# A change to a kernel

A Trainium2 kernel in Tile. Each change is traced through the code before it is run; then its result is given, and at the end why.

## The inputs

From the reference program:

~~~python
D_MODEL = 2048
BATCH = 1
SEQ = 256
DEPTH = 1
GRID_W = 64
GM_GROUPS = 8
GM_HEAD = 128
GM_WIDTH = GM_GROUPS * GM_HEAD
CHUNK = 128
NA_HEADS = 16
NA_HEAD_DIM = 64
NA_WIDTH = NA_HEADS * NA_HEAD_DIM
NA_KR = 8
NA_KC = 16
N_BRANCH = 2
IN_COLS = 2 * GM_WIDTH + 3 * NA_WIDTH + N_BRANCH * D_MODEL
D_FF = 5504
CONV_W = 3
RMS_EPS = 1e-6
LN_EPS = 1e-5
NEG_INF = -1e30
kernel_name = "hybrid_gmlp_natten_convffn_encoder"
_drawn_inputs = setup_inputs
def setup_inputs(seed: int = 0) -> dict:
    key = jax.random.key(seed)
    ks = jax.random.split(key, 17)
    f32 = jnp.float32
    n = lambda k, s: jax.random.normal(k, s, f32)
    return {
        "x": n(ks[0], (BATCH, SEQ, D_MODEL)),
        "norm_mix": 1.0 + 0.1 * n(ks[1], (DEPTH, D_MODEL)),
        "w_in": n(ks[2], (DEPTH, D_MODEL, IN_COLS)) * D_MODEL ** -0.5,
        "gm_ln_g": 1.0 + 0.1 * n(ks[3], (DEPTH, GM_WIDTH)),
        "gm_ln_b": 0.01 * n(ks[4], (DEPTH, GM_WIDTH)),
        "gm_w_s": n(ks[5], (DEPTH, GM_GROUPS, CHUNK, CHUNK)) * CHUNK ** -0.5,
        "gm_b_s": 1.0 + 0.1 * n(ks[6], (DEPTH, GM_GROUPS, CHUNK)),
        "na_rpb": 0.5 * n(ks[7], (DEPTH, NA_HEADS, 2 * NA_KR - 1, 2 * NA_KC - 1)),
        "w_branch": n(ks[8], (DEPTH, GM_WIDTH + NA_WIDTH, D_MODEL)) * GM_WIDTH ** -0.5,
        "w_out": n(ks[9], (DEPTH, D_MODEL, D_MODEL)) * D_MODEL ** -0.5,
        "norm_ffn": 1.0 + 0.1 * n(ks[10], (DEPTH, D_MODEL)),
        "w_up": n(ks[11], (DEPTH, D_MODEL, 2 * D_FF)) * D_MODEL ** -0.5,
        "conv_k": n(ks[12], (DEPTH, CONV_W, 2 * D_FF)) * CONV_W ** -0.5,
        "conv_b": 0.01 * n(ks[13], (DEPTH, 2 * D_FF)),
        "w_down": n(ks[14], (DEPTH, D_FF, D_MODEL)) * D_FF ** -0.5,
        "norm_final": 1.0 + 0.1 * n(ks[15], (D_MODEL,)),
    }
def setup_inputs(seed=0):
    import zlib
    import numpy as np
    out = dict(_drawn_inputs(seed))
    spreads = {}
    factors = {'gm_ln_b': 8.0, 'conv_b': 8.0}
    for name, (base, spread) in spreads.items():
        noise = np.random.default_rng([zlib.crc32(name.encode()), seed]).standard_normal(out[name].shape)
        drawn = base * np.exp(spread * noise) if base else spread * noise
        out[name] = __import__('jax').numpy.asarray(drawn.astype(out[name].dtype))
    for name, factor in factors.items():
        out[name] = (out[name] * factor).astype(out[name].dtype)
    return out
~~~

## The kernel

This version passes the check below. Parts that the changes do not touch are left out, as marked.

~~~python
from contextlib import ExitStack
import concourse.bass as bass
import concourse.tile as tile
from concourse import mybir
from concourse._compat import with_exitstack
from concourse.masks import make_identity
F32 = mybir.dt.float32
F32R = mybir.dt.float32r
AF = mybir.ActivationFunctionType
OP = mybir.AluOpType
AX = mybir.AxisListType
PSUM = bass.MemoryType.PSUM
T = 256
D = 2048
NT = T // 128
KD = D // 128
GMW = 1024
GMG = 8
HEADS = 16
NAW = 1024
DFF = 5504
NF = DFF // 128
IN_COLS = 2 * GMW + 3 * NAW + 2 * D
U0, V0, Q0, K0, VA0, GA0, GB0 = 0, 1024, 2048, 3072, 4096, 5120, 7168
RPB_R, RPB_C = 15, 31
NEG = -1e30
ROWS = T // 64
NBLK = 4
WIN = 32
WIN0 = (0, 8, 24, 32)
UNION = 40
HPG = 4
RUN = (ROWS - 1) * RPB_C + WIN
RMS_EPS = 1e-6
LN_EPS = 1e-5
LOAD_AHEAD = 7
SPLIT_AHEAD = 3
WAKE = (9, 8)
V_QUADS, V_ORDER = ((5, 6), (0, 1, 6, 7, 8, 9, 10, 11, 12, 13, 2, 3, 4, 5, 14, 15))
VA_QUADS, VA_ORDER = ((2, 4, 6), (6, 7, 0, 1, 2, 3, 10, 11, 4, 5, 14, 15, 12, 13, 8, 9))
X_TURN = ((0, 0), (3, 1), (1, 2), (4, 2), (5, 3), (2, 4), (6, 6), (7, 9))
SPLIT_TO = (3, 4, 4, 7, 8, 8, 11, 12, 12)
STATS_AT, NORM_AT, LN_AT, WS_AT, LATE_AT, ATTN_AT = (7, 15, 31, 31, 33, 2)
LOAD_WS, LOAD_LN, LOAD_LATE = (13, (21, 16, 17), 14)
GELU_AT = (21, 18)
X_SUMS = ((1, 3, 4), (2, 6, 9), (6, 18, 19))
GATE_PAIRS = (2, 4, 6)
GATE_QUADS = ((2, 4, 6), (1, 3, 5))
GATE_ORDER = (tuple(range(16)), (0, 1, 4, 5, 2, 3, 8, 9, 6, 7, 12, 13, 10, 11, 14, 15))
OUT_PAIRS = (3, 5)
OUT_QUADS = ((3, 5), (1, 3))
# ... lines 52 to 58 stand in the diff
    nc = tc.nc
    ctx.enter_context(tc.manual_schedule())
    def pool(name, side="left", bufs=1, space=None):
        kw = {} if space is None else {"space": space}
        st = ExitStack()
        p = st.enter_context(tc.tile_pool(name=name, bufs=bufs, side=side, reuse_waits="tile", **kw))
        return p, st
    def keep(name, side="left", bufs=1, space=None):
        p, st = pool(name, side, bufs, space)
        ctx.push(st)
        return p
    psum = keep("psum", bufs=8, space=PSUM)
    const = keep("const")
    wpool = keep("weights")
    tmp = keep("tmp")
    hpool = keep("hT")
    ypool, y_st = pool("yT", "right")
    junk = tmp.tile([128, 512], F32, name="junk")
    def bank():
        return psum.tile([128, 512], F32, name="bank")
    pieces = []
    def plan(src, row0, nk, blocks):
        first = len(pieces)
        for k in range(0, nk, 2):
            pieces.append((src, row0 + k * 128, min(2, nk - k), blocks, 128 * src.shape[-1]))
        return first
    def plan_wide(src, row0, order, c0):
        first = len(pieces)
        for k in order:
            pieces.append((src, row0 + k * 128, 2, (c0, 512, 1, 0), 512))
        return first
    raw, split_t = {}, {}
    whole, units = {}, {}
# ... lines 92 to 94 left out
    def load_to(n):
        while n_loaded[0] < min(n, len(pieces)):
# ... lines 97 to 101 left out
            src, r0, kn, (c0, cn, nb, cs), step = pieces[i]
            w = wpool.tile([128, 2, 512], F32, name="wraw", bufs=LOAD_AHEAD)
            ld = src.shape[-1]
            if i == 0:
                for k in range(kn):
                    nc.sync.dma_start(w[:, k, :cn], src[r0:r0 + 128, c0 + k * step:c0 + k * step + cn])
            elif nb == 1:
                nc.sync.dma_start(
                    w[:, :kn, :cn],
                    bass.AP(tensor=src.tensor, offset=src.offset + r0 * ld + c0,
                            ap=[[ld, 128], [step, kn], [1, cn]]))
            else:
                for b in range(nb):
                    nc.sync.dma_start(
                        w[:, :kn, b * cn:(b + 1) * cn],
                        bass.AP(tensor=src.tensor, offset=src.offset + r0 * ld + c0 + b * cs,
# ... lines 118 to 121 left out
    def split_to(n):
        while n_split[0] < min(n, len(pieces)):
            i = n_split[0]
            n_split[0] += 1
            src, r0, kn, (c0, cn, nb, cs), step = pieces[i]
            w = raw.pop(i)
# ... lines 128 to 146 left out
    def at(i, f):
        tasks.setdefault(i, []).append(f)
    cur = [0]
    def run_tasks(i):
        while tasks.get(i):
            tasks[i].pop(0)()
    def begin(i):
        cur[0] = i
# ... lines 155 to 164 left out
    def natural(src, row0, nk, c0, cn, acts, done):
        n0 = plan(src, row0, nk, (c0, cn, 1, 0))
        return ("nat", n0, nk, cn, acts, done)
    def stationary(src, row0, nk, c0, cn, nb, cs, acts, done):
        n0 = plan(src, row0, nk, (c0, cn, nb, cs))
        return ("ws", n0, nk, cn * nb, acts, done)
    def spread_products(g, ps, i, h, l):
        kind, n0, nk, m, acts, done = g
        k0 = 2 * (i - n0)
        def high(k):
            for b, p in enumerate(ps):
                nc.tensor.matmul(p, h[:, k - k0, b * 128:(b + 1) * 128], acts(k), start=k == 0, stop=k == nk - 1)
        def low(k):
            for b, p in enumerate(ps):
                nc.tensor.matmul(p[:, :T], l[:, k - k0, b * 128:(b + 1) * 128], acts(k)[:, 0, :],
# ... lines 180 to 185 left out
        if len(lows) == 4 or last:
            while lows:
                lows.pop(0)()
        if last:
            high(nk - 1)
    def products(g, ps, i, b, h, l):
        kind, n0, nk, m, acts, done = g
        k0 = 2 * (i - n0)
        for kk in range(min(2, nk - k0)):
            k = k0 + kk
            a = acts(k)
            st, sp = k == 0, k == nk - 1
            p = ps[b][:, :m]
            xh = a[:, 0, b * 128:(b + 1) * 128]
            xl = a[:, 1, b * 128:(b + 1) * 128]
            nc.tensor.matmul(p, xh, h[:, kk, :m], start=st, stop=False)
            nc.tensor.matmul(p, xl, h[:, kk, :m], start=False, stop=False)
            nc.tensor.matmul(p, xh, l[:, kk, :m], start=False, stop=sp)
    lows = []
    def run_group(g, by_block=0):
        kind, n0, nk, m, acts, done = g
        nblk = NT if kind == "nat" else m // 128
        n1 = n0 + (nk + 1) // 2
        ps = None
        for i in range(n0, n1 - by_block):
            begin(i)
            h, l = split_t.pop(i)
            if ps is None:
                ps = [bank() for _ in range(nblk)]
            if kind == "ws":
                spread_products(g, ps, i, h, l)
                continue
            for b in range(nblk):
                products(g, ps, i, b, h, l)
        if not by_block:
            done(ps, n1)
            return
        for b in range(nblk):
            for i in range(n1 - by_block, n1):
                if b == 0:
# ... lines 226 to 232 stand in the diff
            i = n0 + 2 * q
# ... lines 234 to 248 stand in the diff
        at(j, lambda: act_sums_split(box, room, name))
    def triple(p, x, h, l, st, sp):
        xh, xl = x
# ... lines 252 to 290 stand in the diff
        P = C = None
        def x_of(k, t):
            a = acts(k)
            return a[:, 0, t * 128:(t + 1) * 128], a[:, 1, t * 128:(t + 1) * 128]
        def plain(i, t, c):
            h, l = split_t[i]
            triple(C[t][c], x_of(order[i - n0], t), h[:, c], l[:, c], i == n0, i == n1 - 1)
        for i in range(n0, n1 - tail):
            begin(i)
            q, r = divmod(i - n0, 2)
            if C is None:
                c = [bank() for _ in range(4)]
                C = [c[:2], c[2:]]
            if q not in quads:
                for t, c in ((0, 0), (0, 1), (1, 0), (1, 1)) if i > 1 else ((0, 0), (1, 0), (0, 1), (1, 1)):
                    plain(i, t, c)
                split_t.pop(i)
                continue
            st, sp = q == quads[0], q == quads[-1]
            k, k1 = order[2 * q:2 * q + 2]
            if r == 0:
                if st:
                    P = [bank() for _ in range(4)]
                (h0, l0), (h1, l1) = split_t[i], split_t[i + 1]
                triple(P[0], x_of(k, 0), h0[:, 0], l0[:, 0], st, sp)
                triple(C[0][0], x_of(k1, 0), h1[:, 0], l1[:, 0], False, False)
                triple(C[0][1], boxes[q]["acts"]["s"][3], h1[:, 1], l1[:, 1], False, False)
                split_t.pop(i)
# ... lines 319 to 327 stand in the diff
        if not tail:
            done[1](C, n1)
            return
        for t in range(NT):
            for c in range(2):
                for i in range(n1 - tail, n1):
                    if t == 0 and c == 0:
                        begin(i)
                    plain(i, t, c)
                done[1](C, t, c)
    def finish_tasks():
        i = cur[0] + 1
        while any(tasks.values()):
            run_tasks(i)
            i += 1
    ident = const.tile([128, 128], F32)
    make_identity(nc, ident)
    xin, xin_st = pool("xin")
    xs = xin.tile([128, NT, D], F32)
    def load_x(c0, n):
        nc.sync.dma_start(xs[:, :, c0:c0 + n],
                          bass.AP(tensor=x.tensor, offset=x.offset + c0, ap=[[D, 128], [128 * D, NT], [1, n]]))
    def rows(src, off, n):
        return bass.AP(tensor=src.tensor, offset=src.offset + off, ap=[[128, n], [1, 128]])
    def vec_T(name, src, off, n, dst, queue=None):
        t = xin.tile([n, 128], F32, name=name)
        def load():
            (queue or nc.sync).dma_start(t, rows(src, off, n))
        def go():
            p = bank()
            nc.tensor.transpose(p[:, :n], t, ident[:n, :n])
            nc.vector.tensor_copy(dst, p[:, :n])
        return load, go
    gmix = const.tile([128, KD], F32)
    gffn = const.tile([128, KD], F32)
    ck = const.tile([128, 4, 2 * NF], F32)
# ... lines 364 to 366 left out
    def load_ws():
        nc.sync.dma_start(ws_raw, bass.AP(tensor=w_s.tensor, offset=w_s.offset,
# ... lines 369 to 379 left out
    late = [vec_T("gf_rows", norm_ffn, 0, KD, gffn)]
    for j in range(3):
        late.append(vec_T(f"ck_rows{j}", conv_k, j * 2 * DFF, 2 * NF, ck[:, j, :]))
    late.append(vec_T("cb_rows", conv_b, 0, 2 * NF, ck[:, 3, :]))
# ... lines 384 to 404 left out
    def split_pair(p, dsts, gs):
        for kk in range(2):
            nc.scalar.activation(dsts[kk][:, 0, :], p[:, kk * T:(kk + 1) * T], AF.Copy,
                                 scale=1.0 if gs is None else gs[:, kk:kk + 1])
        for kk in range(2):
            hi, lo, v = dsts[kk][:, 0, :].bitcast(F32), dsts[kk][:, 1, :], p[:, kk * T:(kk + 1) * T]
            if gs is None:
                nc.vector.tensor_sub(lo, v, hi)
            else:
                nc.vector.scalar_tensor_tensor(lo, v, gs[:, kk:kk + 1], hi, op0=OP.mult, op1=OP.subtract)
    def split_plain(p, dst):
        nc.scalar.activation(dst[:, 0, :], p, AF.Copy)
        nc.vector.tensor_sub(dst[:, 1, :], p, dst[:, 0, :].bitcast(F32))
    def new_pair(p, name):
        t = p.tile([128, 2, 2, T], F32R, name=name)
        pair_of[p, name] = t
        return [t[:, kk] for kk in range(2)]
    xT, pair_of = [], {}
    for c in range(KD // 2):
        xT += new_pair(hpool, f"h{c}")
    x_pairs = [pair_of[hpool, f"h{c}"] for c in range(KD // 2)]
    def x_chunk(c):
        p = bank()
        for kk in range(2):
            k = c * 2 + kk
            for t in range(NT):
                nc.tensor.transpose(p[:, kk * T + t * 128:kk * T + (t + 1) * 128],
                                    xs[:, t, k * 128:(k + 1) * 128], ident)
        split_pair(p, xT[2 * c:2 * c + 2], gmix[:, 2 * c:2 * c + 2])
    yT = []
    first_rooms = ("t13", "t24", "h13", "h24", "l13", "l24", "s0", "s1", "s2")
    def first_room(name, dt):
        return ypool.tile([128, 2, 512], dt, name=f"y{first_rooms.index('t13' if name == 'f' else name)}")
    def open_y():
        for k in range(KD // 2):
            yT.extend(new_pair(ypool, f"y{k}"))
        ypool.tile([128, Y_GAP // 4], F32, name="gap")
    groups = []
    st1 = {}
    gm_pool = {}
    def post_sums(P, x, spare):
# ... lines 446 to 459 stand in the diff
            gm_pool["v4"] = [[v[t][:, c * 512:(c + 1) * 512] for c in range(2)] for t in range(NT)]
            post_sums(P, gm_pool["v4"], junk)
        at(i + 1, go)
    def ev_v(ps, i):
        add_sums(ps, gm_pool["v4"])
        su = gm_pool["sum"] = const.tile([128, NT], F32, name="vsum")
        def gelu(t):
            v = gm_pool["v"][t]
            nc.scalar.activation(v, v, AF.Gelu_apprx_tanh, scale=st1["r"][:, t:t + 1], accum_out=su[:, t:t + 1])
        for t in range(NT):
            at(GELU_AT[t], lambda t=t: gelu(t))
        at(LN_AT, ln_stats)
    def ln_stats():
        i = cur[0]
        nm = const.tile([128, NT], F32, name="nmu")
        s2 = const.tile([128, NT], F32, name="vs2")
        s4 = const.tile([128, NT, 2], F32, name="vs4")
        nr = const.tile([128, NT], F32, name="nmr")
        su = gm_pool["sum"]
        nc.vector.tensor_scalar(nm, su, -1.0 / GMW, None, op0=OP.mult)
        box = {}
        def squares(t):
            for c in range(2):
                nc.scalar.activation(junk, gm_pool["v"][t][:, c * 512:(c + 1) * 512], AF.Square,
                                     bias=nm[:, t:t + 1], accum_out=s4[:, t, c:c + 1])
        def scale():
            nc.vector.tensor_add(s2, s4[:, :, 0], s4[:, :, 1])
            box["r"] = rstd("ln", s2, GMW, LN_EPS)
            nc.vector.tensor_mul(nr, nm, box["r"])
        def normal(t):
            v = gm_pool["v"][t]
            nc.scalar.activation(v, v, AF.Identity, scale=box["r"][:, t:t + 1], bias=nr[:, t:t + 1])
# ... lines 492 to 501 left out
    def ev_u(j):
        def done(ps, i):
# ... lines 504 to 506 left out
            us = combine(ps)
# ... lines 508 to 515 left out
        return done
    def combine(ps):
        outs = []
        bs = []
        for p in ps:
# ... lines 521 to 526 left out
    def mix(g):
# ... lines 528 to 535 left out
        split_plain(y, yT[g])
    at_pool = {}
    def ev_va_sums(P, i):
        def go():
            va = at_pool["va"] = [first_room(n, F32) for n in ("t13", "t24")]
            at_pool["va4"] = [[v[:, c] for c in range(2)] for v in va]
            post_sums(P, at_pool["va4"], junk)
        at(i + 1, go)
    def ev_va(ps, i):
        add_sums(ps, at_pool["va4"])
# ... lines 546 to 549 left out
        def windows(r):
            for b in range(NBLK):
                c0 = (r % 2) * 64 + WIN0[b]
                nc.gpsimd.dma_start(at_pool["v"][r * WIN:(r + 1) * WIN, b, :],
                                    va[r // 2][c0:c0 + WIN].rearrange("p a b -> p (a b)"))
# ... lines 555 to 562 left out
    def ev_qk(j):
        def done(ps, i):
            a = combine(ps)
            rows_of = (slice(0, 64), slice(64, 128))
            def spread(b):
# ... lines 568 to 573 left out
                for s in range(2):
                    own, oth = rows_of[s], rows_of[1 - s]
                    qs = A.tile([128, T], F32R, name=f"qs{s}")
                    ks = A.tile([128, T], F32R, name=f"ks{s}")
                    nc.scalar.activation(packed(qs[own]), in_blocks(q[own]), AF.Copy)
                    nc.scalar.activation(ks[own], k[own], AF.Copy)
                    nc.scalar.activation(ks[oth], k[own], AF.Copy)
                    nc.vector.tensor_sub(packed(qs[oth]), in_blocks(q[own]), packed(qs[own]).bitcast(F32))
                    nc.vector.tensor_sub(KL[s][own], k[own], ks[own].bitcast(F32))
# ... lines 583 to 588 left out
        return done
    def bias_start(i, g):
        A = at_pool["p"]
        runs = []
        def load(b, r):
# ... lines 594 to 596 left out
            nc.gpsimd.dma_start(
                runs[t][half * 64 + r:half * 64 + 64:ROWS, :, :RUN],
                bass.AP(tensor=rpb.tensor,
                        offset=rpb.offset + (g * HPG * RPB_R + ROWS + r) * RPB_C + WIN0[b] - 16 * b,
                        ap=[[1, 16], [RPB_R * RPB_C, HPG], [1, RUN]]))
        def keep_window(b):
            t, half = divmod(b, 2)
            own = slice(half * 64, (half + 1) * 64)
            bias = at_pool["bias", g][own, t]
            low = {0: 7, NBLK - 1: 23}.get(b, 15)
            high = {0: 22, NBLK - 1: 38}.get(b, 30)
# ... lines 608 to 610 left out
            def select(dst, src, n, side):
                sign, base, k0, k1 = side
                nc.gpsimd.affine_select(out=dst[:, :, k0:k1], in_=src[:, :, k0:k1] if src is dst else src,
                                        pattern=[[0, n], [4 * sign, k1 - k0]], compare_op=OP.is_ge, fill=NEG,
                                        base=base + 4 * sign * k0, channel_multiplier=sign)
            for h in range(HPG):
                run = runs[t][own, h]
                select(bias[:, h].rearrange("p (i k) -> p i k", k=WIN),
                       bass.AP(tensor=run.tensor, offset=run.offset, ap=[run.ap[0], [RPB_C, ROWS], [1, WIN]]),
# ... lines 620 to 631 left out
    def attend(hp, i):
        A = at_pool["p"]
        box = {}
        def scores():
            Q, K, KL = at_pool.pop(("qk", hp))
            pp = [bank() for _ in range(2)]
            for s in range(2):
                for t in range(NT):
                    o = pp[s][:, t * ROWS * UNION:(t + 1) * ROWS * UNION].rearrange("p (r c) -> p r c", r=ROWS)
                    c, k0 = slice(t * 128, (t + 1) * 128), WIN0[2 * t]
                    for n, k in enumerate((K[s], KL[s])):
# ... lines 643 to 646 left out
            for s in range(2):
                for half in range(2):
                    own = slice(half * 64, (half + 1) * 64)
                    v = pp[s][own, :NT * ROWS * UNION].rearrange("p (t r c) -> p t r c", t=NT, c=UNION)
                    nc.vector.scalar_tensor_tensor(
                        sc[own, s].rearrange("p t (r c) -> p t r c", c=WIN), v[:, :, :, half * 8:half * 8 + WIN], 0.125,
                        bias[own, :, (2 * hp + s) % HPG].rearrange("p t (r c) -> p t r c", c=WIN),
# ... lines 654 to 657 left out
            box.update(p=sc, mx=mx, sm=sm)
            if hp % 2 and hp < HEADS // 2 - 1:
                bias_start(cur[0] + 1, hp // 2 + 1)
        def soft():
            sc, mx, sm = box["p"], box["mx"], box["sm"]
# ... lines 663 to 667 left out
        def weigh():
            sc, sm = box["p"], box["sm"]
# ... lines 670 to 672 left out
        def turn():
            sc = box["p"]
# ... lines 675 to 681 left out
            box["pT"] = pT
        def apply():
            pT = box["pT"]
# ... lines 685 to 691 left out
            at_pool["done"] = at_pool.get("done", 0) + 1
# ... lines 693 to 698 left out
        at(i + 5, turn)
# ... lines 700 to 703 left out
    def ev_gate(br, j):
        def done(ps, i):
# ... lines 706 to 708 left out
            for t in range(NT):
                nc.scalar.activation(g[:, t, :], ps[t], AF.Sigmoid, scale=st1["r"][:, t:t + 1])
        return done
    def ev_gate_sums(br):
        def done(P, i):
            def go():
                gate_tile(br)
                mg["x", br] = [[mg["t", br][:, t, c * 512:(c + 1) * 512] for c in range(2)] for t in range(NT)]
                post_sums(P, mg["x", br], junk)
            at(i + 1, go)
        return done
    def ev_gate_wide(br):
        def done(ps, i):
            g = mg["t", br]
            add_sums(ps, mg["x", br])
# ... lines 724 to 729 left out
        return done
    def ev_branch(br, j):
        def done(ps, i):
            g = mg[br, j]
            for t in range(NT):
                nc.vector.tensor_mul(g[:, t, :], ps[t], g[:, t, :])
            if br == 1:
                for t in range(NT):
                    nc.vector.tensor_add(g[:, t, :], g[:, t, :], mg[0, j][:, t, :])
                at(i + 2, lambda: turn_m(j))
        return done
    def open_m(half):
        p, mg["m_st", half] = pool(f"mT{half}")
        for c in range(half * 4, half * 4 + 4):
            mg["mT"] += new_pair(p, f"m{c}")
            mg["pairs"].append(pair_of[p, f"m{c}"])
    mg["mT"], mg["pairs"] = [], []
    def turn_m(j):
        if j == 2:
            open_m(1)
        g = mg[1, j]
        for k2 in range(2):
            p = bank()
            for kk in range(2):
                c = k2 * 2 + kk
                for t in range(NT):
                    nc.tensor.transpose(p[:, kk * T + t * 128:kk * T + (t + 1) * 128],
                                        g[:, t, c * 128:(c + 1) * 128], ident)
            k = j * 4 + k2 * 2
            split_pair(p, mg["mT"][k:k + 2], None)
    rs = {}
    def ev_sums(j, room):
        def done(P, i):
            x2 = rs["x2"]
            p1, p5, p6, p7 = P
            x11, x12, x21, x22 = (x2[:, t, c * 512:(c + 1) * 512] for t in range(2) for c in (j, j + 1))
            m = {}
            def first_half():
                ab, cd = room("t13", F32), room("t24", F32)
# ... lines 769 to 782 stand in the diff
    def load_residual(j):
        nc.gpsimd.dma_start(rs["x2"][:, :, j * 512:(j + 1) * 512],
                            bass.AP(tensor=x.tensor, offset=x.offset + j * 512,
                                    ap=[[D, 128], [128 * D, NT], [1, 512]]))
    def ev_out(g):
        def done(ps, i):
            x2 = rs["x2"]
            for t in range(NT):
                for c in range(2):
                    v = x2[:, t, (2 * g + c) * 512:(2 * g + c + 1) * 512]
                    nc.vector.tensor_add(v, ps[t][c], v)
            def squares(j):
                for t in range(NT):
                    nc.scalar.activation(junk, x2[:, t, j * 512:(j + 1) * 512], AF.Square,
                                         accum_out=rs["ss"][:, t, j:j + 1])
            for c in range(2):
                at(i + TURN_X2[g] + c, lambda j=2 * g + c: turn_x2(j))
                at(i + 3 + c, lambda j=2 * g + c: squares(j))
            if g == 1:
                at(i + 5, norm2)
        return done
    def norm2():
        s = const.tile([128, NT], F32, name="ss2")
        nc.vector.tensor_reduce(s, rs["ss"], axis=AX.X, op=OP.add)
        r = rstd("n2", s, D, RMS_EPS)
        at(cur[0] + 3, lambda: rs.__setitem__("rb", bcast_cols(r)))
    def turn_x2(j):
        x2 = rs["x2"]
        for k2 in range(2):
            p = bank()
            for kk in range(2):
                c = j * 4 + k2 * 2 + kk
                for t in range(NT):
                    nc.tensor.transpose(p[:, kk * T + t * 128:kk * T + (t + 1) * 128],
                                        x2[:, t, c * 128:(c + 1) * 128], ident)
            k = j * 4 + k2 * 2
            rs["h", k], rs["h", k + 1] = new_pair(hpool, f"h{k // 2}")
            split_pair(p, (rs["h", k], rs["h", k + 1]), gffn[:, k:k + 2])
    ff = {}
    def ev_up(f0, nb):
# ... lines 823 to 828 stand in the diff
                u = tmp.tile([128, T], F32, name="ta", bufs=6)
                nc.vector.tensor_add(u, p[:, :T], t)
                a.append(u)
            def conv(b):
                c = []
                for u, ch in ((a[b], f0 + b), (a[n + b], NF + f0 + b)):
                    nc.vector.tensor_mul(u, u, rs["rb"])
                    v = ff["p"].tile([128, T], F32, name="tc", bufs=4)
                    nc.scalar.activation(v, u, AF.Identity, scale=ck[:, 1, ch:ch + 1], bias=ck[:, 3, ch:ch + 1])
                    c.append((u, v, ch))
                for u, v, ch in c:
                    nc.vector.scalar_tensor_tensor(v[:, 1:], u[:, :T - 1], ck[:, 0, ch:ch + 1], v[:, 1:],
                                                   op0=OP.mult, op1=OP.add)
                    nc.vector.scalar_tensor_tensor(v[:, :T - 1], u[:, 1:], ck[:, 2, ch:ch + 1], v[:, :T - 1],
                                                   op0=OP.mult, op1=OP.add)
                at(cur[0] + 1, lambda: gate(b, c[0][1], c[1][1]))
            def gate(b, g, v):
# ... lines 846 to 851 stand in the diff
        return done
    fin = {}
    def add_down(p, t, j):
        x2 = rs["x2"]
        c = slice(j * 512, (j + 1) * 512)
        nc.vector.tensor_add(x2[:, t, c], p, x2[:, t, c])
    def square_columns(t, j):
        nc.scalar.activation(junk, rs["x2"][:, t, j * 512:(j + 1) * 512], AF.Square,
                             accum_out=fin["ss"][:, t, j:j + 1])
    def scale_columns(t, j):
        c = rs["x2"][:, t, j * 512:(j + 1) * 512]
        nc.vector.tensor_mul(c, c, fin["g", j])
    def ev_down(ps, i):
        for j in range(2):
            for t in range(NT):
                add_down(ps[t][j], t, j)
        def squares(j):
            for t in range(NT):
                square_columns(t, j)
        def columns(j):
            for t in range(NT):
                scale_columns(t, j)
            fin["load"]()
        for j in range(2):
            at(i + 2 + j, lambda j=j: squares(j))
            at(i + 4 + j, lambda j=j: columns(j))
    def finish_start():
        fin["part"] = const.tile([128, NT], F32, name="part")
        nc.vector.tensor_reduce(fin["part"], fin["ss"][:, :, 0:2], axis=AX.X, op=OP.add)
        nc.vector.tensor_scalar(fin["part"], fin["part"], 1.0 / D, RMS_EPS, op0=OP.mult, op1=OP.add)
    def finish(ps, t, c):
        x2 = rs["x2"]
        add_down(ps[t][c], t, 2 + c)
# ... lines 885 to 913 left out
                (nc.scalar if n == 3 else nc.sync).dma_start(out[0, t * 128:(t + 1) * 128, cuts[n]:cuts[n + 1]],
                                                             x2[:, t, cuts[n]:cuts[n + 1]])
        if t:
            write()
        else:
            fin["out"] = write
    w_in2 = w_in[0]
    w_br, w_o, w_u, w_d = w_branch[0], w_out[0], w_up[0], w_down[0]
    xt = lambda k: xT[k]
    s_room = {}
    def sums_room(name, dt):
        return s_room["p"].tile([128, 2, 512], dt, name=name)
    def odd_room(name, dt):
        return s_room["odd"].tile([128, 2, 512], dt, name=name)
    first_sums = {2 * q: {} for q, _, _ in X_SUMS}
    g_v = wide(w_in2, 0, V_ORDER, V0, xt, V_QUADS, first_room, (ev_v_sums, ev_v), first_sums,
               odd_room)
    g_va = wide(w_in2, 0, VA_ORDER, VA0, xt, VA_QUADS, first_room, (ev_va_sums, ev_va), first_sums)
    for n, (q, i, j) in enumerate(X_SUMS):
        sum_acts_at(i, j, first_sums[2 * q], lambda q=q: x_pairs[q],
                    lambda name, dt, i=i: first_room("s2" if name == "f" and i < 9 else name, dt), f"s{n}")
    g_u = [stationary(w_in2, 0, KD, U0 + j * 512, 512, 1, 0, xt, ev_u(j)) for j in range(2)]
    def g_qk(j):
        return stationary(w_in2, 0, KD, Q0 + j * 256, 256, 2, K0 - Q0, xt, ev_qk(j))
    def g_gate(br, j):
        return natural(w_in2, 0, KD, (GA0, GB0)[br] + j * 512, 512, xt, ev_gate(br, j))
    def g_branch(br, j):
        return natural(w_br, br * 1024, 8, j * 512, 512, lambda k: yT[br * 8 + k], ev_branch(br, j))
    g_at = [g_qk(0), g_gate(0, 0), g_qk(1), g_gate(1, 0), g_qk(2), g_gate(0, 1), g_qk(3), g_gate(1, 1),
            g_branch(0, 0), g_branch(0, 1)]
    g_m = [g_branch(1, 0), g_branch(1, 1)]
    x_sums, m_sums = ({2 * q: {} for q in qs} for qs in (GATE_PAIRS, OUT_PAIRS))
    g_gw = [wide(w_in2, 0, GATE_ORDER[br], (GA0, GB0)[br] + 1024, xt, GATE_QUADS[br], sums_room,
# ... lines 947 to 953 stand in the diff
    for n, q in enumerate(OUT_PAIRS):
        i = g_o[0][1] + 3 + 3 * n
        sum_acts_at(i, i + 1, m_sums[2 * q], lambda q=q: mg["pairs"][q], sums_room, f"s{n}")
    g_up = []
# ... lines 958 to 968 stand in the diff
    at(0, lambda: x_chunk(0))
    at(0, lambda: first["rest"]())
    at(0, lambda: keep_awake(WAKE[1]))
    for c, i in X_TURN[1:]:
        at(i, lambda c=c: x_chunk(c))
    xsq = const.tile([128, NT, 4], F32)
    def x_stats(c, t):
        nc.scalar.activation(junk, xs[:, t, c * 512:(c + 1) * 512], AF.Square, accum_out=xsq[:, t, c:c + 1])
    def x_norm():
        s = const.tile([128, NT], F32, name="ss1")
        nc.vector.tensor_reduce(s, xsq, axis=AX.X, op=OP.add)
        r = rstd("n1", s, D, RMS_EPS)
        st1["r"] = r
    for n in range(8):
        at(STATS_AT + n, lambda n=n: x_stats(*divmod(n, 2)))
    at(NORM_AT, x_norm)
    at(LATE_AT, lambda: st1.__setitem__("rb", bcast_cols(st1["r"])))
    G, G_st = pool("gmlp", "right")
    gm_pool["p"] = G
    gm_pool["wsT"] = G.tile([128, GMG, 128], F32, name="wsT")
    gm_pool["g"] = G.tile([128, GMW], F32, name="lng")
    gm_pool["b"] = G.tile([128, GMW], F32, name="lnb")
    gm_pool["bs"] = G.tile([128, GMG, 128], F32, name="bsb")
    preload[LOAD_WS] = [load_ws]
    for n, (dst, src) in enumerate(((gm_pool["g"], ln_g), (gm_pool["b"], ln_b),
                                    (gm_pool["bs"].rearrange("p a b -> p (a b)"), b_s))):
        preload[LOAD_LN[n]] = [lambda dst=dst, src=src: nc.sync.dma_start(
            dst, bass.AP(tensor=src.tensor, offset=src.offset, ap=[[0, 128], [1, GMW]]))]
    def turn_ws(h):
        p = bank()
        for g in range(4):
            nc.tensor.transpose(p[:, g * 128:(g + 1) * 128], ws_raw[:, h * 4 + g, :], ident)
# ... lines 1001 to 1003 left out
    preload[LOAD_LATE] = [ld for ld, _ in late]
    for n, (_, f) in enumerate(late):
        at(LATE_AT + n // 2, f)
    def open_attn():
        xin_st.close()
        A, at_pool["st"] = pool("attn")
# ... lines 1010 to 1016 left out
    s_room["odd"], odd_st = pool("odd")
# ... lines 1018 to 1023 left out
    G_st.close()
    mg["p"], mg_st = pool("merge", "right")
    for g in g_at[1:]:
        run_group(g)
    run_group(g_m[0])
    assert at_pool["done"] == HEADS // 2
    at_pool["st"].close()
    open_m(0)
    s_room["p"], s_st = pool("sums")
    for g in g_m[1:]:
        run_group(g)
    for g in g_gw:
        run_wide(g)
    s_st.close()
    for g in g_m2:
        run_group(g)
    rs["ss"] = const.tile([128, NT, 4], F32, name="ss_2")
    def open_x2():
        mg_st.close()
        y_st.close()
        xp, xp_st = pool("x2", "right")
        ctx.push(xp_st)
        rs["x2"] = xp.tile([128, NT, D], F32, name="x2")
        s_room["p"], s_room["st"] = pool("sums")
        for j in range(4):
            load_residual(j)
    at(g_o[0][1] + 2, open_x2)
    for g in g_o:
        run_wide(g)
    s_room["st"].close()
    for half in (1, 0):
        mg["m_st", half].close()
    fa, fa_st = pool("act")
# ... lines 1057 to 1062 stand in the diff
    at(g_up[0][1] + 3, open_conv)
    for g in g_up:
        run_group(g)
    def open_fin():
        fc["st"].close()
        fin["p"], fin_st = pool("fin", "right")
        ctx.push(fin_st)
        for _ in range(2):
            load_fin()
    fin["ss"] = const.tile([128, NT, 4], F32, name="ss_3")
    at(g_dn[0][1] + 6, open_fin)
    def load_fin():
        j = fin["next"] = fin.get("next", -1) + 1
        fin["g", j] = fin["p"].tile([128, 512], F32, name="gfin", bufs=2)
        nc.gpsimd.dma_start(fin["g", j], bass.AP(tensor=norm_final.tensor, offset=norm_final.offset + j * 512,
                                                 ap=[[0, 128], [1, 512]]))
    fin["load"] = load_fin
    at(g_dn[1][1] + 20, sqrt_ready)
    at(g_dn[1][1] + 24, finish_start)
    run_wide(g_dn[0])
    run_wide(g_dn[1], SPLIT_AHEAD + 1)
    finish_tasks()
_INS = ['x', 'norm_mix', 'w_in', 'gm_ln_g', 'gm_ln_b', 'gm_w_s', 'gm_b_s', 'na_rpb', 'w_branch', 'w_out',
        'norm_ffn', 'w_up', 'conv_k', 'conv_b', 'w_down', 'norm_final']
_OUTS = [((1, 256, 2048), 'float32')]
def kernel(**inputs):
    import numpy as _np
    import concourse.bacc as _bacc
    import concourse.tile as _tile
    from concourse import mybir as _mybir
    from concourse.bass_utils import run_bass_kernel_spmd as _run
    nc = _bacc.Bacc("TRN2", target_bir_lowering=False, num_devices=1, dynamic_dma_scratch_size=4096)
    arrays, args = {}, []
# ... lines 1096 to 1099 left out
    for i, (shape, dtype) in enumerate(_OUTS):
# ... lines 1101 to 1105 left out
    got = tuple(r.results[0][f"out_{i}_dram"] for i in range(len(_OUTS)))
    return got[0]
~~~

## The check

Each version is built for the chip and then run in the instruction-level simulator with its race detector on. The run must end, and the outputs must be finite and agree with the reference within bounds. A version can fail by a data race, a semaphore race, a deadlock, NaN or inf, wrong values, a read of memory that it has not written, or a refusal by the build. The simulator fills memory that was never written with NaN and refuses most reads of bytes that still belong to an earlier tile. Tile gives a tile its slot at its first write; tiles of one tag take their slots in the order in which the code first writes them, while other ready work may be reordered; a deadlock over slots is found when the kernel is built.

## Change 1, to the kernel above

~~~diff
--- before.py
+++ after.py
@@ -52,7 +52,8 @@
 OUT_ORDER = (tuple(range(16)), (0, 1, 6, 7, 2, 3, 10, 11, 4, 5, 8, 9, 12, 13, 14, 15))
 TURN_X2 = (13, 1)
 Y_GAP = 224
-DOWN_QUADS = ((2, 4, 6, 8, 10, 12, 14, 16, 18), (3, 5, 7, 9, 11, 13, 15, 17))
+DOWN_PAIRS = (3, 5, 7, 9, 11, 12, 14, 16, 17, 19, 20)
+DOWN_QUADS = (DOWN_PAIRS, (1, 3, 5, 7, 8, 10, 12, 13, 15, 17, 18))
 @with_exitstack
 def trunk_kernel(ctx, tc, x, norm_mix, w_in, ln_g, ln_b, w_s, b_s, rpb, w_branch, w_out,
                  norm_ffn, w_up, conv_k, conv_b, w_down, norm_final, out):
@@ -226,7 +227,7 @@
                     begin(i)
                 products(g, ps, i, b, *split_t[i])
             done(ps, b)
-    def wide(src, row0, order, c0, acts, quads, room, done, sums=None, odd=None, lead=5):
+    def wide(src, row0, order, c0, acts, quads, room, done, sums=None, odd=None, stored=None):
         n0 = plan_wide(src, row0, order, c0)
         boxes = {}
         for n, q in enumerate(quads):
@@ -234,15 +235,16 @@
             own = odd if odd and n % 2 else room
             whole[i] = whole[i + 1] = None
             units[i], units[i + 1] = 1, 2
+            late = q - 1 in quads
             b = boxes[q] = {}
-            if sums is None:
+            if stored:
                 b["acts"] = {}
-                sum_acts_at(i - 5, i - 4, b["acts"], lambda k=order[2 * q]: ff["ap"][k // 2], room, "s")
+                at(i - 4, lambda n=n, b=b, k=order[2 * q]: stored(k // 2, n, b["acts"]))
             else:
                 b["acts"] = sums[order[2 * q]]
-            at(i - lead, lambda i=i, b=b: weight_sums(i, b, room))
-            at(i - 2, lambda b=b, own=own: weight_sums_split(b, own, 0))
-            at(i - 1, lambda b=b, own=own: weight_sums_split(b, own, 1))
+            at(i - 1 if late else i - 3, lambda i=i, b=b: weight_sums(i, b, room))
+            for h in range(2):
+                at(i - 1 + h if late else i - 2, lambda b=b, own=own, h=h: weight_sums_split(b, own, h))
         return ("wide", n0, order, acts, quads, boxes, done)
     def sum_acts_at(i, j, box, pair, room, name):
         at(i, lambda: act_sums(pair(), box, room))
@@ -252,39 +254,40 @@
         nc.tensor.matmul(p, xh, h, start=st, stop=False)
         nc.tensor.matmul(p, xl, h, start=False, stop=False)
         nc.tensor.matmul(p, xh, l, start=False, stop=sp)
+    def act_blocks(w, a11, a21, a12, a22):
+        s3, n1, p2, s4 = (w[:, n * 128:(n + 1) * 128] for n in range(4))
+        nc.vector.tensor_sub(s3, a11, a21)
+        nc.vector.tensor_sub(n1, a22, a21)
+        nc.vector.tensor_add(p2, n1, a11)
+        nc.vector.tensor_sub(s4, a12, p2)
     def act_sums(a, box, room):
         w = room("f", F32)
         f = w[:, 0].rearrange("p (k t) -> p k t", k=2)
         nc.vector.tensor_add(f, a[:, :, 0, :].bitcast(F32), a[:, :, 1, :].bitcast(F32))
-        s1, s2, s3, s4 = (w[:, 1, n * 128:(n + 1) * 128] for n in range(4))
-        nc.vector.tensor_add(s1, f[:, 0, 128:], f[:, 1, 128:])
-        nc.vector.tensor_sub(s3, f[:, 0, :128], f[:, 0, 128:])
-        nc.vector.tensor_sub(s2, s1, f[:, 0, :128])
-        nc.vector.tensor_sub(s4, f[:, 1, :128], s2)
+        act_blocks(w[:, 1], *(f[:, k, t * 128:(t + 1) * 128] for k in range(2) for t in range(2)))
         box["w"] = w
     def act_sums_split(box, room, name):
         w = box.pop("w")
         o = room(name, F32R)
         nc.scalar.activation(o[:, 0], w[:, 1], AF.Copy)
         nc.vector.tensor_sub(o[:, 1], w[:, 1], o[:, 0].bitcast(F32))
-        box["s"] = [(o[:, 0, n * 128:(n + 1) * 128], o[:, 1, n * 128:(n + 1) * 128]) for n in range(4)]
+        box["s"] = sums_of(o)
+    def sums_of(o):
+        return [(o[:, 0, n * 128:(n + 1) * 128], o[:, 1, n * 128:(n + 1) * 128]) for n in range(4)]
     def weight_sums(i, box, room):
         r0, r1 = whole.pop(i), whole.pop(i + 1)
         t13, t24 = room("t13", F32), room("t24", F32)
-        nc.gpsimd.tensor_sub(t13[:, 0], r0[:, 1], r0[:, 0])
-        nc.gpsimd.tensor_sub(t13[:, 1], r1[:, 1], r0[:, 1])
-        nc.gpsimd.tensor_sub(t24[:, 0], r1[:, 1], t13[:, 0])
-        nc.gpsimd.tensor_sub(t24[:, 1], r1[:, 0], t24[:, 0])
+        nc.vector.tensor_add(t13[:, 0], r0[:, 0], r0[:, 1])
+        nc.vector.tensor_add(t24[:, 1], t13[:, 0], r1[:, 1])
+        nc.vector.tensor_add(t13[:, 1], r0[:, 1], r1[:, 1])
+        nc.vector.tensor_add(t24[:, 0], r1[:, 0], t24[:, 1])
         box["w"] = (t13, t24)
-        box["t"] = {}
     def weight_sums_split(box, room, n):
-        t = box["w"][n]
-        name = ("13", "24")[n]
+        t, name = box["w"][n], ("13", "24")[n]
         h, l = room("h" + name, F32R), room("l" + name, F32R)
         nc.scalar.activation(h, t, AF.Copy)
         nc.vector.tensor_sub(l, t, h.bitcast(F32))
-        box["t"][1 + n] = (h[:, 0], l[:, 0])
-        box["t"][3 + n] = (h[:, 1], l[:, 1])
+        box.setdefault("t", {}).update({m: (h[:, c], l[:, c]) for c, m in enumerate(((1, 3), (4, 2))[n])})
     def run_wide(g, tail=0):
         kind, n0, order, acts, quads, boxes, done = g
         n1 = n0 + len(order)
@@ -319,9 +322,9 @@
                 split_t.pop(i + 1)
                 continue
             S, W = boxes[q]["acts"]["s"], boxes[q]["t"]
-            triple(P[1], S[0], *W[1], st, sp)
-            triple(P[3], S[2], *W[3], st, sp)
-            triple(P[2], S[1], *W[2], st, sp)
+            triple(P[1], S[1], *W[1], st, sp)
+            triple(P[3], S[0], *W[3], st, sp)
+            triple(P[2], S[2], *W[2], st, sp)
             triple(C[1][0], x_of(k1, 1), *W[4], False, False)
             if sp:
                 done[0](P, i)
@@ -446,14 +449,14 @@
         p1, p5, p6, p7 = P
         (x11, x12), (x21, x22) = x
         nc.scalar.activation(x11, p1, AF.Copy)
-        nc.vector.tensor_add(spare, p6, x11)
+        nc.vector.tensor_sub(spare, x11, p6)
         nc.vector.tensor_add(x12, p5, spare)
         nc.vector.tensor_add(x21, p7, spare)
         nc.vector.tensor_add(x22, p5, x21)
     def add_sums(ps, x):
         for t in range(NT):
             for c in range(2):
-                nc.vector.tensor_add(x[t][c], ps[t][c], x[t][c])
+                (nc.vector.tensor_sub if c else nc.vector.tensor_add)(x[t][c], ps[t][c], x[t][c])
     def ev_v_sums(P, i):
         def go():
             v = gm_pool["v"] = [gm_pool["p"].tile([128, GMW], F32, name=f"vg{t}") for t in range(NT)]
@@ -769,14 +772,14 @@
                 m["v"], m["u3"], m["w"] = cd[:, 0], cd[:, 1], ab[:, 0]
                 nc.scalar.activation(ab[:, 0], p1, AF.Copy)
                 nc.vector.tensor_add(x11, p1, x11)
-                nc.vector.tensor_add(ab[:, 1], p6, ab[:, 0])
+                nc.vector.tensor_sub(ab[:, 1], ab[:, 0], p6)
                 nc.vector.tensor_add(m["v"], p5, ab[:, 1])
                 nc.vector.tensor_add(m["u3"], p7, ab[:, 1])
                 nc.vector.tensor_add(m["w"], p5, m["u3"])
             def second_half():
-                nc.vector.tensor_add(x12, x12, m["v"])
+                nc.vector.tensor_sub(x12, x12, m["v"])
                 nc.vector.tensor_add(x21, x21, m["u3"])
-                nc.vector.tensor_add(x22, x22, m["w"])
+                nc.vector.tensor_sub(x22, x22, m["w"])
             at(i + 1, first_half)
             at(i + 2, second_half)
         return done
@@ -823,6 +826,7 @@
         def done(ps, i):
             n = nb
             a = []
+            own = {}
             for p in ps:
                 t = tmp.tile([128, T], F32, name="tb", bufs=3)
                 nc.scalar.activation(t, p[:, T:], AF.Copy)
@@ -846,6 +850,17 @@
                 nc.scalar.activation(g, g, AF.Silu)
                 nc.vector.tensor_mul(g, g, v)
                 at(cur[0] + 1, lambda: split_plain(g, ff["a"][f0 + b]))
+                own[b] = g
+                if b and f0 // 2 in ff["kept"]:
+                    at(cur[0] + 2, sums)
+                    at(cur[0] + 3, sums_split)
+            def sums():
+                own["w"] = ff["more"].tile([128, 512], F32, name="sw")
+                act_blocks(own["w"], *(own[k][:, t * 128:(t + 1) * 128] for k in range(2) for t in range(2)))
+            def sums_split():
+                o = ff["more"].tile([128, 2, 512], F32R, name="so")
+                split_plain(own["w"], o)
+                nc.gpsimd.dma_start(ff["kept"][f0 // 2], o.bitcast(F32))
             at(i + 1, lambda: conv(0))
             if n > 1:
                 at(i + (5 if f0 + 3 == NF else 3), lambda: conv(1))
@@ -947,7 +962,7 @@
                  (ev_gate_sums(br), ev_gate_wide(br)), x_sums) for br in range(2)]
     g_m2 = [g_branch(br, j) for j in (2, 3) for br in range(2)]
     g_o = [wide(w_o, 0, OUT_ORDER[g], g * 1024, lambda k: mg["mT"][k], OUT_QUADS[g], sums_room,
-                (ev_sums(2 * g, sums_room), ev_out(g)), m_sums, lead=5 if g else 3) for g in range(2)]
+                (ev_sums(2 * g, sums_room), ev_out(g)), m_sums) for g in range(2)]
     for n, q in enumerate(GATE_PAIRS):
         i = g_gw[0][1] - 3 + 3 * n
         sum_acts_at(i, i + 1, x_sums[2 * q], lambda q=q: x_pairs[q], sums_room, f"s{n}")
@@ -958,11 +973,22 @@
     for f in range(0, NF, 2):
         nb = min(2, NF - f)
         g_up.append(stationary(w_u, 0, KD, f * 128, nb * 128, 2, DFF, lambda k: rs["h", k], ev_up(f, nb)))
-    h_room = {n: f"h{i}" for i, n in enumerate(("t13", "t24", "h13", "h24", "l13", "l24", "f", "s"))}
+    h_room = {n: f"h{i}" for i, n in enumerate(("t13", "t24", "h13", "h24", "l13", "l24", "s0", "s1"))}
     def down_room(name, dt):
         return hpool.tile([128, 2, 512], dt, name=h_room[name])
-    g_dn = [wide(w_d, 0, range(NF), g * 1024, lambda k: ff["a"][k], DOWN_QUADS[g], down_room,
-                 (ev_sums(2 * g, down_room), ev_down if g == 0 else finish)) for g in range(2)]
+    def stored(pair, n, box):
+        o = down_room(f"s{n % 2}", F32R)
+        nc.gpsimd.dma_start(o.bitcast(F32), ff["kept"][pair])
+        box["s"] = sums_of(o)
+    def down_order(g):
+        free = [p for p in range(NF // 2) if p not in DOWN_PAIRS]
+        kept = list(DOWN_PAIRS)
+        pairs = [(kept if q in DOWN_QUADS[g] else free).pop(0) for q in range(NF // 2)]
+        return tuple(2 * p + kk for p in pairs for kk in range(2)) + (NF - 1,)
+    g_dn = [wide(w_d, 0, down_order(g), g * 1024, lambda k: ff["a"][k], DOWN_QUADS[g], down_room,
+                 (ev_sums(2 * g, down_room), ev_down if g == 0 else finish), stored=stored) for g in range(2)]
+    dram = keep("dram", space=bass.MemoryType.DRAM)
+    ff["kept"] = {p: dram.tile([128, 2, 512], F32, name=f"sums{p}") for p in DOWN_PAIRS}
     preload[0] = [lambda: load_x(0, 256)]
     for n, (c, _) in enumerate(X_TURN[1:]):
         preload[n + 2] = [lambda c=c: load_x(256 * c, 256)]
@@ -1057,6 +1083,8 @@
     ctx.push(fa_st)
     ff["ap"] = [fa.tile([128, min(2, NF - k), 2, T], F32R, name=f"a{k // 2}") for k in range(0, NF, 2)]
     ff["a"] = [ff["ap"][k // 2][:, k % 2] for k in range(NF)]
+    ff["more"], more_st = pool("more")
+    ctx.push(more_st)
     fc = {}
     def open_conv():
         ff["p"], fc["st"] = pool("conv", "right")
~~~

### Trace

1. Hunks in order.
- Constants: `DOWN_PAIRS` (11 pairs), and `DOWN_QUADS` becomes two 11-entry tuples, the second starting at quad 1.
- `wide`: `stored` replaces `lead`. `weight_sums` moves from `i - lead` to `i - 3` (or `i - 1` if late); both halves of its split go to `i - 2` (or `i - 1`, `i`).
- `act_blocks`, `act_sums`, `weight_sums`, `weight_sums_split`: new block sums, GpSimd subtractions become VectorE additions, and the 24 half maps to (4, 2).
- `run_wide`: S indices permuted.
- `post_sums`, `add_sums`, `ev_sums`: signs.
- `ev_up`: `own`, `sums`, `sums_split`, tags `sw` and `so`, DRAM writes.
- `g_o`: loses `lead`.
- Down: tags `s0`, `s1` on h6, h7; `stored`, `down_order`, a DRAM pool.
- `more` pool.

2. Do the signs still give the product? The generator passes (k,t) in order a11, a21, a12, a22, as the signature wants.
- S is s3=a11-a21, n1=a22-a21, p2=a11+a22-a21, s4=a12-p2.
- W1=b11+b12, W3=b12+b22, W2=b11+b12+b22, W4=W2+b21; `t24[:, 1]` is W2 and maps to 2.
- P = a11b11, n1·W1, p2·W2, s3·W3. `spare` is p1-p6.
- C12 = s4·b22 - (n1W1 + a11b11 - p2W2) = a12b22 + a11b12.
- C21 = a22W4 + s3W3 + a11b11 - p2W2: b11 gives a21, b21 gives a22, and b12 and b22 cancel.
- C22 is the negative of n1W1 + s3W3 + a11b11 - p2W2, which is a21b12 + a22b22.
- `ev_sums` has the same signs: x12 and x22 subtract, x21 adds. The values agree.

3. Are the stored sums the right ones? `own[b] = g` is set in `gate`. With i the end of an up group, gate(1) runs at i+4, `sums` at i+6 and `sums_split` at i+7.
- The next group's conv first takes a `tc` slot (bufs=4, four per group) at i+9, after the read.
- For f0=40, conv(1) runs at i+5, so `sums` is at i+8, still before i+9.
- For f0=42, b is 0 only and nothing is stored; pair 21 is not in `DOWN_PAIRS`.
- Each kept pair is therefore written once under its own DRAM name. The first read, pair 3 at n0+2, follows.

4. Does `down_order` match `stored`? There are 21 full pairs, 11 kept and 10 free, so ten plain places per group. Kept pairs are popped in ascending order at the quads, so `order[2 * q] // 2` is the kept pair. Index 42 closes as a plain step with `stop` true. The activations, the weights and the fetch all use that order.

5. Do `s0` and `s1` collide for adjacent quads? Group 0, q=11 (n=4) has i=n0+22 and uses s0. q=12 (n=5) is fetched at n0+20 into s1, last read by q=9 at n0+19. The GpSimd DMA waits on matmuls that need nothing behind it, so no cycle arises. `o.bitcast(F32)` on both DMA ends avoids the cast that the Trainium skill's DMA page ties to float32r destinations.

6. Late quads: q=12 in group 0 has i=n0+24. `weight_sums` and split 0 run at n0+23, split 1 at n0+24, and use is at n0+25. h13 is still read by q=11's matmuls at n0+23. ScalarE may wait there for TensorE, but those matmuls need W of q=11, split at n0+20, and S fetched at n0+18, all issued earlier. So the wait ends.

7. Other users of `t13` and `t24` in the down phase: `ev_sums` calls `room("t13", F32), room("t24", F32)` in `first_half`, with `down_room`, so h0 and h1. hpool has bufs=1, one slot per name.
- Group 0's last quad is 20: r=0 at n0+40, r=1 at n0+41. There `done[0](P, i)` is called with i=n0+41.
- `first_half` is queued for n0+42 and `second_half` for n0+43.
- Group 1 starts at n0+43, since `plan_wide` adds one piece per k and there are 43.
- Its first quad is 1, so i = n0+43+2 = n0+45. Quad 0 is not in the tuple, so it is not late.
- `weight_sums` is at i-3 = n0+42, and both splits at i-2 = n0+43.
The two users of one slot land on the same task index.

8. Question: does the slot pass cleanly from one to the other? `run_tasks` pops from the front. `weight_sums` for quad 1 was put in the list when `g_dn` was made; `first_half` is appended during n0+41. So at n0+42:
- VectorE writes t13 and t24, the quad's tiles.
- Then `nc.scalar.activation(ab[:, 0], p1, AF.Copy)` makes the first write of a second tile of tag h0.
That write needs the first t13 released. Its readers are `nc.scalar.activation(h, t, AF.Copy)` and `nc.vector.tensor_sub(l, t, ...)` in the split, both issued at n0+43. The ScalarE copy at n0+42 thus waits for a ScalarE copy behind it. The Trainium skill's PSUM page states that ScalarE and VectorE queues are strict FIFO, so if Tile keeps the code order the later one cannot overtake.

9. Would the opposite order of the two tasks escape? With `first_half` first, `weight_sums` on VectorE at n0+42 would wait for `second_half`, VectorE reads of `m["v"]`, `m["u3"]` and `m["w"]` at n0+43. That is again an engine behind itself, so the cycle does not hang on list order. It would open only if Tile moved the split ahead of `first_half`; `tc.manual_schedule()` points to code order, though its body is not printed.

10. Did neighbouring wide groups meet the same point? In `g_o`, group 0's last quad 5 ends at n0+11, so its halves run at n0+12 and n0+13; group 1's quad 1 starts its sums at n0+15, after both. The gate groups and V use `junk`, not a room. Before the change, down group 0 ended with quad 18 (halves at n0+38 and n0+39) while group 1 began sums at n0+44. The overlap is new and confined to the down projection.

11. Space: `more` adds 2 KiB plus 4 KiB per partition. The total cannot be formed from the printed lines.

12. Weighing: algebra, order, DRAM writers and late quads close. The slot of tag h0 at n0+42 is asked for by two users whose lifetimes interleave on one in-order engine, on any task order. Unless the scheduler reorders across it, the build should report a deadlock over slots before any value is computed. Space and an unseen rule on float32r producers are lesser risks.

Verdict before the run: it deadlocks (chance of passing: 17 in 100).

### Result

The version deadlocked.

~~~text
DeadlockException: Deadlock detected!
Tile h0_12089 (needed by I-12091, InstActivation from kernel.py::773) is waiting for a slot of tag 'h0' (without tag= or offset=, a tile's tag is its name) of pool 'hT' (bufs=1); all of that tag's slots are held by h0_12083.
Tile gfin_12229 (needed by I-12230, InstDMACopy from kernel.py::1105) is waiting for a slot of tag 'gfin' (without tag= or offset=, a tile's tag is its name) of pool 'fin' (bufs=2); all of that tag's slots are held by gfin_11300, gfin_11302.
Tile bank_12130 (needed by I-12134, InstMatmult from kernel.py::254) is waiting for a slot of tag 'bank' (without tag= or offset=, a tile's tag is its name) of pool 'psum' (bufs=8); all of that tag's slots are held by bank_11148, bank_11149, bank_11150, bank_11151, bank_11304, bank_11305, bank_11306, bank_11307.
Tile wraw_12213 (needed by I-12214, InstDMACopy from kernel.py::110) is waiting for a slot of tag 'wraw' (without tag= or offset=, a tile's tag is its name) of pool 'weights' (bufs=7); all of that tag's slots are held by wraw_12038, wraw_12057, wraw_12077, wraw_12113, wraw_12146, wraw_12164, wraw_12187.
If the tiles on a line above must be live at the same time, raise bufs= for their tag or give some of them another tag.
  line 1131, in kernel: with _tile.TileContext(nc) as tc:
~~~

## Trying a fix

Steps 7 to 9 found this fault. `h0_12083` is the `t13` tile of group 1's quad 1, and `h0_12089`, needed by I-12091 at line 773, is `ab` of `first_half`. The `gfin`, `bank` and `wraw` lines are engines held up behind that wait, so quad 1's sums must start after `second_half`.

~~~diff
--- before.py
+++ after.py
@@ -236,5 +236,5 @@
             whole[i] = whole[i + 1] = None
             units[i], units[i + 1] = 1, 2
-            late = q - 1 in quads
+            late = q - 1 in quads or (stored and q == 1)
             b = boxes[q] = {}
             if stored:
~~~

Quad 1's sums move from n0+42 to n0+44 and its splits to n0+44 and n0+45, after `second_half` at n0+43; its products read them at n0+46. Quad 3 asks for `t13` again only at n0+46, after both splits. Only the down projection changes. The first raw piece stays held two steps longer and the second one step longer, as for other late quads. The hidden loading lines, total space and the unproven later steps and values remain risks. Chance of passing: 81 in 100.

The patched version passed the check.

The run confirms that starting quad 1's sums after `second_half` ends the deadlock, and that the deferred steps agree with the reference; the patched version was not run on a chip. The patch cures the fault for the check. It gives up two of the four steps by which quad 1's sums ran ahead of the products that read them at n0+46, one step of its first split and two of its second, and keeps the rest of the change. The printed code shows no second place to mend.

## Why change 1 failed

Deciding rule, from the code and the message: with one slot, a tag's second tile cannot be written until the first tile's readers have run, and here a reader stands behind the writer on the same in-order engine. Before the change, distance protected these lines: the halves of group 0 ran at n0+38 and n0+39, and group 1's first sums at n0+44, so the two users of `h0` never interleaved.

On a chip. The build stops while the instructions are being ordered, so no program exists and nothing reaches a chip.

The trace in hindsight. Steps 7 and 8 decided the case and hold. Step 8's list of readers leaves one out: `nc.vector.tensor_add(t24[:, 1], t13[:, 0], r1[:, 1])` inside `weight_sums` also reads `t13`, at n0+42, which does not change the cycle.

Step 9's opposite order was not run. Its use of `tc.manual_schedule()` rested on an unprinted body; the deadlock shows that no reordering opened the cycle. Step 5 checked alternation inside group 0 only: quad 20 (n=10) and group 1's first quad (n=0) both take `s0`. The message does not name that tag, and the patched version passes with that order unchanged. The doubts of steps 11 and 12, space and float32r producers, are settled by the patched version, which keeps `more` and those lines.

To carry over. When a change moves task offsets or the last and first quads of successive groups, list every user of each one-slot tag by task index across the group boundary, and check that no reader of the first tile stands behind the second tile's first write on an in-order engine, or waits for work that does.
